# A change to a kernel

A Trainium2 kernel in Tile for eight cores. Each change is traced through the code before it is run; then its result is given, and at the end why.

## The inputs

From the reference program:

~~~python
D_MODEL = 1024
BATCH = 1
SEQ = 512
DEPTH = 1
N_HEADS_A = 8
HEAD_DIM = 64
N_KV_GROUPS = 2
Q_PER_GROUP = N_HEADS_A // N_KV_GROUPS
D_ATTN = N_HEADS_A * HEAD_DIM
D_KV = N_KV_GROUPS * HEAD_DIM
CMP_BLOCK = 32
CMP_STRIDE = 16
CMP_HIDDEN = 256
SLC_BLOCK = 64
N_SELECT = 16
N_LOCAL = 2
WINDOW = 512
Q_CHUNK = 128
ATTN_SCALE = HEAD_DIM ** -0.5
NEG = -1e30
FORCE_SCORE = 1e4
D_RNN = D_MODEL
N_RNN_BLOCKS = 16
RNN_BLOCK = D_RNN // N_RNN_BLOCKS
CONV_WIDTH = 4
LRU_C = 8.0
D_FF = 4 * D_MODEL
EPS = 1e-6
IN_SIZES = (D_ATTN, D_KV, D_KV, D_KV, D_KV, D_KV, D_KV, N_HEADS_A * 3, D_RNN, D_RNN, D_MODEL, D_MODEL)
IN_SPLITS = tuple(int(v) for v in np.cumsum(IN_SIZES)[:-1])
D_IN = int(sum(IN_SIZES))
kernel_name = "hybrid_nsa_rglru_gated_block"
~~~

The reference program's inputs, by name, type and shape, before any split over the cores:

~~~text
x: bfloat16 [1, 512, 1024]
norm1_w: bfloat16 [1, 1024]
w_in: bfloat16 [1, 1024, 5400]
cmp_pos_k: bfloat16 [1, 32, 64]
cmp_pos_v: bfloat16 [1, 32, 64]
cmp_k_w1: bfloat16 [1, 2048, 256]
cmp_k_w2: bfloat16 [1, 256, 64]
cmp_v_w1: bfloat16 [1, 2048, 256]
cmp_v_w2: bfloat16 [1, 256, 64]
conv_w: bfloat16 [1, 4, 1024]
conv_b: bfloat16 [1, 1024]
lru_w_a: bfloat16 [1, 16, 64, 64]
lru_b_a: bfloat16 [1, 1024]
lru_w_i: bfloat16 [1, 16, 64, 64]
lru_b_i: bfloat16 [1, 1024]
lru_lambda: bfloat16 [1, 1024]
w_up_attn: bfloat16 [1, 512, 1024]
w_up_rnn: bfloat16 [1, 1024, 1024]
w_out: bfloat16 [1, 1024, 1024]
norm2_w: bfloat16 [1, 1024]
mlp_w1: bfloat16 [1, 1024, 4096]
mlp_w2: bfloat16 [1, 4096, 1024]
final_norm_w: bfloat16 [1024]
~~~

## The kernel

This version passes the check below.

~~~python
import concourse.bass as bass
import concourse.tile as tile
from concourse import mybir
ALL = ("core_a", "core_b", "hbm")
BF = mybir.dt.bfloat16
F32 = mybir.dt.float32
AF = mybir.ActivationFunctionType
OP = mybir.AluOpType
AX = mybir.AxisListType
NEG = -1e30
EPS = 1e-6
GROUPS = [list(range(8))]
def input_shard_spec():
    return {
        "conv_w": (None, None, ALL),
        "conv_b": (None, ALL),
        "lru_w_a": (None, ALL, None, None),
        "lru_b_a": (None, ALL),
        "lru_w_i": (None, ALL, None, None),
        "lru_b_i": (None, ALL),
        "lru_lambda": (None, ALL),
        "cmp_k_w1": (None, None, ("core_b", "hbm")),
        "cmp_v_w1": (None, None, ("core_b", "hbm")),
        "w_up_attn": (None, None, ALL),
        "w_up_rnn": (None, None, ALL),
        "mlp_w1": (None, None, ALL),
        "mlp_w2": (None, ALL, None),
    }
def kernel(tc, ins, outs):
    nc = tc.nc
    x, out = ins["x"][0], outs[0][0]
    w_in = ins["w_in"][0]
    pid = nc.sync.partition_id()
    grp = pid // 4
    ET = mybir.EngineType
    ordered = {ET.PE, ET.DVE, ET.Activation, ET.Pool, ET.SP}
    with tc.sbuf_pool(name="sb", bufs=1) as sb, tc.psum_pool(name="ps", bufs=1) as psp, tc.manual_schedule(engines=ordered):
        def T(name, shape, dt=BF, tag=None):
            return sb.tile(shape, dt, name=name, tag=tag or name)
        nbuf = {"z": 3, "s": 3, "o": 2}
        def ps(tag, shape=(128, 512), dt=F32):
            return psp.tile(list(shape), dt, name=tag, tag=tag, bufs=nbuf[tag])
        mm = nc.tensor.matmul
        act = nc.scalar.activation
        vts = nc.vector.tensor_scalar
        vtt = nc.vector.tensor_tensor
        stt = nc.vector.scalar_tensor_tensor
        nc.scalar.preload_act_table_set("natural_log_exp_and_others")
        ident = T("ident", [128, 128])
        nc.gpsimd.memset(ident[:], 1.0)
        nc.gpsimd.affine_select(ident[:], ident[:], pattern=[[-1, 128]], compare_op=OP.is_equal, fill=0.0, base=0, channel_multiplier=1)
        powc = T("powc", [128, 1], F32)
        nc.vector.memset(powc[:], -0.5)
        tiny = T("tiny", [128, 1], F32)
        nc.vector.memset(tiny[:], 1e-36)
        xt = T("xt", [128, 4, 1024], tag="B")
        for i in range(4):
            nc.sync.dma_start(out=xt[:, i, :], in_=x[i * 128:(i + 1) * 128, :])
        vecn = T("vecn", [8, 128])
        nc.scalar.dma_start(out=vecn[:], in_=ins["norm1_w"][0].rearrange("(a b) -> a b", b=128))
        vecs = T("vecs", [16, 128])
        for i, t in enumerate((ins["norm2_w"][0], ins["final_norm_w"][:])):
            nc.scalar.dma_start(out=vecs[8 * i:8 * i + 8, :], in_=t.rearrange("(a b) -> a b", b=128))
        vecb = T("vecb", [32, 136])
        nc.gpsimd.dma_start(out=vecb[0:4, 0:128], in_=ins["conv_w"][0])
        for i, k in enumerate(("conv_b", "lru_b_a", "lru_b_i", "lru_lambda")):
            nc.gpsimd.dma_start(out=vecb[4 + i:5 + i, 0:128], in_=ins[k][:, :])
        pos = T("pos", [32, 128])
        nc.gpsimd.dma_start(out=pos[:, 0:64], in_=ins["cmp_pos_k"][0])
        nc.gpsimd.dma_start(out=pos[:, 64:128], in_=ins["cmp_pos_v"][0])
        def wload(dst, col, n):
            nc.sync.dma_start(out=dst, in_=w_in[:, bass.ds(col, n)].rearrange("(j p) c -> p j c", p=128))
        wqk = T("wqk", [128, 8, 2, 64])
        wload(wqk[:, :, 1, :], pid * 128 - grp * 448 + 768, 64)
        wload(wqk[:, :, 0, :], pid * 64, 64)
        wxr = T("wxr", [128, 8, 128])
        wload(wxr[:], pid * 128 + 1304, 128)
        wc = T("wc", [128, 8, 2, 64])
        wload(wc[:, :, 0, :], grp * 64 + 512, 64)
        wload(wc[:, :, 1, :], grp * 64 + 640, 64)
        wgr = T("wgr", [128, 8, 128])
        wload(wgr[:], pid * 128 + 2328, 128)
        wg3 = T("wg3", [128, 8, 3])
        wload(wg3[:], pid * 3 + 1280, 3)
        cw1 = T("cw1", [128, 32, 64])
        wga = T("wga", [128, 8, 128])
        wgb = T("wgb", [128, 8, 128])
        xo = T("xo", [64, 1024])
        wua = T("wua", [128, 8, 128])
        wua_src = ins["w_up_attn"][0].rearrange("(h d) c -> d h c", d=64)
        wur = T("wur", [128, 8, 128])
        wo = T("wo", [128, 8, 1024])
        w1 = T("w1", [128, 8, 512])
        w2 = T("w2", [128, 4, 1024])
        def gate(dst, src):
            nc.vector.tensor_copy(dst, src)
        cw2k = T("cw2k", [128, 4, 128])
        cw2v = T("cw2v", [128, 4, 64])
        wa = T("wa", [128, 128])
        wi = T("wi", [128, 128])
        nc.vector.memset(wa[:], 0.0)
        nc.vector.memset(wi[:], 0.0)
        nc.vector.memset(cw2k[:], 0.0)
        nc.vector.memset(cw2v[:], 0.0)
        for t, k in ((wa, "lru_w_a"), (wi, "lru_w_i")):
            nc.gpsimd.dma_start(out=t[0:64, 0:64], in_=ins[k][0, 0])
            nc.gpsimd.dma_start(out=t[64:128, 64:128], in_=ins[k][0, 1])
        nc.gpsimd.dma_start(out=cw2k[0:64, :, 0:64], in_=ins["cmp_k_w2"][0].rearrange("(j p) c -> p j c", p=64))
        nc.gpsimd.dma_start(out=cw2v[64:128, :, :], in_=ins["cmp_v_w2"][0].rearrange("(j p) c -> p j c", p=64))
        onesd = T("onesd", [128, 128])
        nc.vector.memset(onesd[:], 1.0 / 1024.0)
        g4 = (nc.vector.partition_id() // 4) * 4
        xr = T("xr", [128, 515])
        nc.vector.memset(xr[:, 0:3], 0.0)
        hg = T("hg", [128, 32])
        nc.vector.memset(hg[:], 0.0)
        kcT = T("kcT", [128, 128])
        nc.vector.memset(kcT[:, 32:128], 0.0)
        vecp = ps("o", [128, 24], BF)
        nc.tensor.transpose(vecp[:, 0:8], vecn[:], ident[0:8, 0:8])
        vec = T("vec", [128, 24], F32)
        nc.vector.tensor_copy(vec[:, 0:8], vecp[:, 0:8])
        n1w, n2w, fw = vec[:, 0:8], vec[:, 8:16], vec[:, 16:24]
        junk = T("junk", [128, 1024], tag="gel")
        ssq = T("ssq", [128, 4], F32)
        msq = T("msq", [128, 4], F32)
        rstd = T("rstd", [128, 4], F32)
        rhi, rlo = T("rhi", [128, 4]), T("rlo", [128, 4])
        xnT = T("xnT", [128, 8, 512])
        for h in range(2):
            for i in (2 * h, 2 * h + 1):
                act(junk[:], xt[:, i, :], AF.Square, accum_out=ssq[:, i:i + 1])
            for j2 in range(4):
                tp = ps("z" if j2 % 2 else "s", [128, 2, 256], BF)
                for e in range(2):
                    for i in range(2):
                        j = 2 * j2 + e
                        nc.tensor.transpose(tp[:, e, i * 128:(i + 1) * 128], xt[:, 2 * h + i, j * 128:(j + 1) * 128], ident[:])
                for e in range(2):
                    j = 2 * j2 + e
                    d = xnT[:, j, 256 * h:256 * h + 256]
                    if e == 1 and h == 1 and j2 >= 2:
                        act(d, tp[:, e, :], AF.Copy, scale=n1w[:, j:j + 1])
                    else:
                        nc.vector.tensor_scalar_mul(d, tp[:, e, :], n1w[:, j:j + 1])
                if h == 1 and j2 == 1:
                    vts(msq[:], ssq[:], 1.0 / 1024.0, EPS, op0=OP.mult, op1=OP.add)
                    nc.gpsimd.tensor_tensor(rstd[:], msq[:], powc[:, 0:1].to_broadcast([128, 4]), op=OP.pow)
        nc.vector.tensor_copy(rhi[:], rstd[:])
        vtt(rlo[:], rstd[:], rhi[:], op=OP.subtract)
        rb = T("rb", [128, 512], F32)
        def row_broadcast():
            rbp = ps("s")
            for i in range(4):
                for n, r in enumerate((rhi, rlo)):
                    mm(rbp[:, 128 * i:128 * i + 128], lhsT=r[:, i:i + 1].to_broadcast([128, 128]), rhs=ident[:], start=(n == 0), stop=(n == 1))
            nc.scalar.copy(rb[:], rbp[:])
        def proj(lhs, tag="z"):
            p = ps(tag)
            for j in range(8):
                mm(p[:], lhsT=lhs(j), rhs=xnT[:, j, :], start=(j == 0), stop=(j == 7))
            return p
        def exchange(dst, src, **pattern):
            with tc.collective(replica_groups=GROUPS, shared_outs=[dst], sems=1) as cc:
                (recv,) = cc.sems
                inc = cc.remote_dma_broadcast_einops(dst, src, remote_sem=recv, **pattern)
                cc.wait_inc(recv, inc, acquire=[dst])
        GATHER = dict(repeat="R p f -> S p R f")
        SCATTER = dict(rearrange="R p S f -> S p R f")
        def gelu_x2(dst, xin, sq, inner, th):
            act(sq, xin, AF.Square)
            vts(sq, sq, 0.044715, 1.0, op0=OP.mult, op1=OP.add)
            vtt(inner, xin, sq, op=OP.mult)
            r = act(th, inner, AF.Tanh, scale=0.7978845608028654)
            stt(dst, in0=th, scalar=1.0, in1=xin, op0=OP.add, op1=OP.mult)
            return r
        qkp = ps("z")
        for h in range(2):
            for j in range(8):
                mm(qkp[:, 256 * h:256 * h + 256], lhsT=wqk[:, j, :, :], rhs=xnT[:, j, 256 * h:256 * h + 256], start=(j == 0), stop=(j == 7))
            if h == 0:
                vecq = ps("s", [128, 80], BF)
                nc.tensor.transpose(vecq[:, 0:8], vecb[0:8, 0:128], ident[0:8, 0:8])
                nc.tensor.transpose(vecq[:, 32:64], pos[:], ident[0:32, 0:32])
                nc.tensor.transpose(vecq[:, 64:80], vecs[:], ident[0:16, 0:16])
        row_broadcast()
        vecc = T("vecc", [128, 8], F32)
        nc.vector.tensor_copy(vecc[:], vecq[:, 0:8])
        posT = T("posT", [128, 32])
        nc.vector.tensor_copy(posT[:], vecq[:, 32:64])
        nc.vector.tensor_copy(vec[:, 8:24], vecq[:, 64:80])
        cvw, cvb, ba, bi, lam = vecc[:, 0:4], vecc[:, 4:5], vecc[:, 5:6], vecc[:, 6:7], vecc[:, 7:8]
        sp8 = T("sp8", [128, 6], F32)
        nc.vector.tensor_scalar_mul(sp8[:, 0:1], lam, -1.0)
        vtt(sp8[:, 1:2], lam, sp8[:, 0:1], op=OP.min)
        act(sp8[:, 2:3], sp8[:, 1:2], AF.Exp)
        act(sp8[:, 3:4], sp8[:, 2:3], AF.Ln, bias=1.0)
        nc.scalar.preload_act_table_set("exp_and_others")
        cvd = T("cvd", [128, 4, 128])
        for i in range(4):
            nc.gpsimd.tensor_scalar_mul(cvd[:, i, :], ident[:], cvw[:, i:i + 1])
        qT = T("qT", [128, 512])
        vtt(qT[:], qkp[:], rb[:], op=OP.mult)
        kvA = T("kvA", [64, 8, 512], tag="D")
        exchange(kvA[:], qT[64:128, :], **GATHER)
        gate(cw1[:, 0, 0:1], qT[:, 0:1])
        for lo, k in ((0, "cmp_k_w1"), (64, "cmp_v_w1")):
            nc.sync.dma_start(out=cw1[lo:lo + 64, :, :], in_=ins[k][0].rearrange("(a d) h -> d a h", d=64))
        wload(wga[:], pid * 128 + 3352, 128)
        wload(wgb[:], pid * 128 + 4376, 128)
        xrp = proj(lambda j: wxr[:, j, :])
        stt(sp8[:, 4:5], in0=sp8[:, 0:1], scalar=0.0, in1=sp8[:, 3:4], op0=OP.max, op1=OP.add)
        nc.vector.tensor_scalar_mul(sp8[:, 5:6], sp8[:, 4:5], -4.0)
        nc.vector.tensor_scalar_mul(sp8[:, 4:5], sp8[:, 4:5], 4.0)
        cpos, cneg = sp8[:, 4:5], sp8[:, 5:6]
        hb = T("hb", [128, 2], F32)
        nc.vector.tensor_scalar_mul(hb[:, 0:1], ba, 0.5)
        nc.vector.tensor_scalar_mul(hb[:, 1:2], bi, 0.5)
        vtt(xr[:, 3:515], xrp[:], rb[:], op=OP.mult)
        cp = proj(lambda j: wc[:, j, :, :])
        xcp = ps("z")
        for i in range(4):
            mm(xcp[:], lhsT=cvd[:, i, :], rhs=xr[:, i:i + 512], start=(i == 0), stop=(i == 3))
        kcvc = T("kcvc", [128, 512])
        vtt(kcvc[:], cp[:], rb[:], op=OP.mult)
        xcb = T("xcb", [128, 512])
        act(xcb[:], xcp[:], AF.Identity, bias=cvb)
        kT = [T("ks", [128, 512]), T("kw", [128, 512])]
        vaug = T("vaug", [128, 4, 2, 65])
        hgl = T("hgl", [128, 4, 128])
        vcaug = T("vcaug", [128, 65])
        nc.gpsimd.memset(kT[0][64:128, :], 0.0)
        nc.gpsimd.memset(kT[1][64:128, :], 0.0)
        mk = T("mk", [128, 128])
        nc.gpsimd.memset(mk[:], 0.0)
        nc.gpsimd.affine_select(mk[:], mk[:], pattern=[[-1, 128]], compare_op=OP.is_ge, fill=NEG, base=0, channel_multiplier=1)
        mt = T("mt", [128, 128])
        nc.gpsimd.memset(mt[:], 0.0)
        nc.gpsimd.affine_select(mt[:], mt[:], pattern=[[1, 128]], compare_op=OP.is_ge, fill=NEG, base=0, channel_multiplier=-1)
        nc.gpsimd.memset(vaug[:, :, :, 64:65], 1.0)
        nc.gpsimd.memset(hgl[:], 0.0)
        nc.gpsimd.memset(vcaug[:, 64:65], 1.0)
        mtc = T("mtc", [128, 512])
        nc.gpsimd.memset(mtc[:], 0.0)
        nc.gpsimd.affine_select(mtc[:], mtc[:], pattern=[[1, 512]], compare_op=OP.is_ge, fill=NEG, base=-31, channel_multiplier=-16)
        mkc = T("mkc", [128, 4, 31])
        nc.gpsimd.memset(mkc[:], 0.0)
        nc.gpsimd.affine_select(mkc[:], mkc[:], pattern=[[128, 4], [-16, 31]], compare_op=OP.is_ge, fill=NEG, base=-31, channel_multiplier=1)
        grp_ = proj(lambda j: wgr[:, j, :])
        rp, ip = ps("z"), ps("z")
        mm(rp[:], lhsT=wa[:], rhs=xcb[:], start=True, stop=True)
        mm(ip[:], lhsT=wi[:], rhs=xcb[:], start=True, stop=True)
        tr, ti_ = T("tr", [128, 512], F32), T("ti", [128, 512], F32)
        u, av, bv = T("u", [128, 512], F32), T("av", [128, 512], F32), T("bv", [128, 512], F32)
        gr, g1, g2, g3 = (T(n, [128, 512], F32, tag=n) for n in ("gr", "g1", "g2", "g3"))
        gel = T("gel", [128, 512], F32)
        kb = T("kb", [128, 31, 32])
        vd = T("vd", [128, 512])
        def load_kb(hf):
            vtt(kb[:, :, hf * 16:hf * 16 + 16],
                kcvc[:, hf * 16:hf * 16 + 496].rearrange("p (n s) -> p n s", s=16),
                posT[:, hf * 16:hf * 16 + 16].unsqueeze(1).to_broadcast([128, 31, 16]), op=OP.add)
        for a in range(2):
            nc.vector.tensor_copy(kT[a][0:64, :], kvA[:, bass.ds(g4 + 2 * a, 1), :].squeeze(1))
        load_kb(0)
        load_kb(1)
        for a in range(2):
            nc.vector.tensor_copy(vd[64 * a:64 * a + 64, :], kvA[:, bass.ds(g4 + 2 * a + 1, 1), :].squeeze(1))
        vtt(gr[:], grp_[:], rb[:], op=OP.mult)
        act(tr[:], rp[:], AF.Tanh, scale=0.5, bias=hb[:, 0:1])
        act(av[:], tr[:], AF.Exp, scale=cneg, bias=cneg)
        act(u[:], tr[:], AF.Tanh, scale=cpos, bias=cpos)
        act(g1[:], gr[:], AF.Square)
        negm = T("negm", [128, 3, 4])
        scm = T("scm", [128, 4, 31], F32)
        acc = T("acc", [128, 3, 2, 64], F32)
        att = T("att", [128, 4, 64])
        attT = [T("attT0", [128, 128]), T("attT1", [128, 128])]
        den = T("den", [128, 2, 3, 2], F32)
        def row_max(a, qi):
            nk = 128 * (qi + 1)
            sp = ps("s")
            mm(sp[:, 0:nk], lhsT=qT[:, qi * 128:(qi + 1) * 128], rhs=kT[a][:, 0:nk], start=True, stop=False)
            mm(sp[:, nk - 128:nk], lhsT=ident[:], rhs=mk[:], start=False, stop=True)
            nc.vector.tensor_reduce(negm[:, a, qi:qi + 1], sp[:, 0:nk], axis=AX.X, op=OP.max, negate=True)
        def minus_max(dst, a, q0, q1, stop):
            for qi in range(q0 // 128, q1 // 128):
                o = qi * 128 - q0
                mm(dst[:, o:o + 128], lhsT=negm[:, a, qi:qi + 1].to_broadcast([128, 128]), rhs=ident[:], start=False, stop=stop and o + q0 + 128 == q1)
        row_max(0, 0)
        row_max(1, 0)
        row_max(0, 1)
        row_max(1, 1)
        hk, hv = ps("o", [128, 31]), ps("o", [128, 31])
        for a in range(32):
            for t, lo in ((hk, 0), (hv, 64)):
                mm(t[lo:lo + 64, :], lhsT=cw1[lo:lo + 64, a, :], rhs=kb[lo:lo + 64, :, a], start=(a == 0), stop=(a == 31), tile_position=(lo, lo))
        hx = T("hx", [128, 31], F32)
        hsq, hin, hth = (T(n, [128, 31], F32) for n in ("hsq", "hin", "hth"))
        nc.vector.tensor_copy(hx[0:64, :], hk[0:64, :])
        nc.vector.tensor_copy(hx[64:128, :], hv[64:128, :])
        act(hsq[:], hx[:], AF.Square)
        act(ti_[:], ip[:], AF.Tanh, scale=0.5, bias=hb[:, 1:2])
        row_max(0, 2)
        vts(hsq[:], hsq[:], 0.044715, 1.0, op0=OP.mult, op1=OP.add)
        vtt(hin[:], hx[:], hsq[:], op=OP.mult)
        act(hth[:], hin[:], AF.Tanh, scale=0.7978845608028654)
        vts(g1[:], g1[:], 0.044715, 1.0, op0=OP.mult, op1=OP.add)
        stt(hg[:, 0:31], in0=hth[:], scalar=1.0, in1=hx[:], op0=OP.add, op1=OP.mult)
        hgA = T("hgA", [128, 8, 32])
        exchange(hgA[:], hg[:], **GATHER)
        gate(wur[:, 0, 0:1], hg[:, 0:1])
        vtt(g2[:], gr[:], g1[:], op=OP.mult)
        gp = ps("z", [128, 4, 4])
        for i in range(4):
            for j in range(8):
                mm(gp[:, i, 0:3], lhsT=xnT[:, j, i * 128:(i + 1) * 128], rhs=wg3[:, j, :], start=(j == 0), stop=(j == 7))
        act(bv[:], av[:], AF.Square)
        act(g3[:], g2[:], AF.Tanh, scale=0.7978845608028654)
        row_max(1, 2)
        vtp = ps("z", [128, 4, 128], BF)
        for i in range(4):
            nc.tensor.transpose(vtp[:, i, :], vd[:, 128 * i:128 * i + 128], ident[:])
        nc.scalar.copy(vaug[:, :, :, 0:64], vtp[:].rearrange("p i (a d) -> p i a d", a=2))
        for c in range(2):
            nc.sync.dma_start(out=xo[32 * c:32 * c + 32, :], in_=x[bass.ds(pid * 32 + 256 * c, 32), :])
        for lo in (0, 64):
            nc.sync.dma_start(out=wua[lo:lo + 64, :, :], in_=wua_src)
        nc.sync.dma_start(out=wur[:], in_=ins["w_up_rnn"][0].rearrange("(j p) c -> p j c", p=128))
        def load_wo(q):
            nc.sync.dma_start(out=wo[:, 2 * q:2 * q + 2, :], in_=ins["w_out"][0, 256 * q:256 * q + 256, :].rearrange("(j p) c -> p j c", p=128))
        def load_w1(q):
            nc.sync.dma_start(out=w1[:, 4 * q:4 * q + 4, :], in_=ins["mlp_w1"][0, 512 * q:512 * q + 512, :].rearrange("(j p) c -> p j c", p=128))
        def load_w2(q):
            nc.sync.dma_start(out=w2[:, 2 * q:2 * q + 2, :], in_=ins["mlp_w2"][0, 256 * q:256 * q + 256, :].rearrange("(j p) c -> p j c", p=128))
        load_wo(0)
        load_wo(1)
        load_wo(2)
        nc.gpsimd.tensor_scalar_add(ti_[:], ti_[:], 1.0)
        nc.gpsimd.tensor_tensor(ti_[:], ti_[:], xcb[:], op=OP.mult)
        nc.gpsimd.tensor_scalar_add(g3[:], g3[:], 1.0)
        nc.gpsimd.tensor_tensor(gel[:], g3[:], gr[:], op=OP.mult)
        gt = T("gt", [128, 4, 3], F32)
        gates = T("gates", [128, 3, 4], F32)
        vtt(gt[:], gp[:, :, 0:3], rstd[:].unsqueeze(2).to_broadcast([128, 4, 3]), op=OP.mult)
        act(gt[:], gt[:], AF.Tanh, scale=0.5)
        nc.scalar.preload_act_table_set("natural_log_exp_and_others")
        stt(u[:], in0=bv[:], scalar=1.0, in1=u[:], op0=OP.add, op1=OP.mult)
        act(bv[:], u[:], AF.Ln, scale=0.25, bias=tiny[:])
        act(bv[:], bv[:], AF.Exp, scale=0.5)
        gas, gbs = T("gas", [128, 512], F32), T("gbs", [128, 512], F32)
        gap = proj(lambda j: wga[:, j, :])
        nc.vector.tensor_copy(hgl[:, :, 0:32], hgA[:, bass.ds(g4, 4), :])
        row_max(0, 3)
        row_max(1, 3)
        kcp = ps("o", [128, 32])
        vcp = ps("o", [128, 64])
        for i in range(4):
            mm(kcp[:], lhsT=cw2k[:, i, :], rhs=hgl[:, i, 0:32], start=(i == 0), stop=(i == 3))
        for i in range(4):
            mm(vcp[:], lhsT=hgl[:, i, :], rhs=cw2v[:, i, :], start=(i == 0), stop=(i == 3))
        nc.vector.tensor_scalar_mul(kcT[:, 0:32], kcp[:], 0.5)
        nc.vector.tensor_scalar_mul(vcaug[:, 0:64], vcp[:], 0.5)
        scp = ps("o", [128, 4, 32])
        for qi in range(4):
            mm(scp[:, qi, 0:31], lhsT=qT[:, qi * 128:(qi + 1) * 128], rhs=kcT[:, 0:31], start=True, stop=True)
        vtt(scm[:], scp[:, :, 0:31], mkc[:], op=OP.add)
        nc.vector.tensor_reduce(negm[:, 2, :], scm[:], axis=AX.X, op=OP.max, negate=True)
        nc.vector.tensor_scalar_min(negm[:, 2, :], negm[:, 2, :], 1e29)
        vts(gates[:, 0:2, :], gt[:, :, 1:3].rearrange("p i g -> p g i"), 0.5, 0.5, op0=OP.mult, op1=OP.add)
        vts(gates[:, 2, :], gt[:, :, 0], 0.5, 0.5, op0=OP.mult, op1=OP.add)
        hs = T("hs", [128, 512], F32)
        rnT = [T("rnT0", [128, 256]), T("rnT1", [128, 256])]
        attA = [T(f"attA{c}", [128, 8, 128]) for c in range(2)]
        rnA = [T(f"rnA{c}", [128, 8, 256]) for c in range(2)]
        def recur(c):
            sl = slice(256 * c, 256 * c + 256)
            nc.vector.tensor_tensor_scan(hs[:, sl], av[:, sl], bv[:, sl], 0.0 if c == 0 else hs[:, 255:256], op0=OP.mult, op1=OP.add)
            stt(rnT[c][:], in0=hs[:, sl], scalar=0.5, in1=gel[:, sl], op0=OP.mult, op1=OP.mult)
            exchange(rnA[c][:], rnT[c][:], **GATHER)
        pT = {}
        def scores(c, a):
            q0, q1 = 256 * c, 256 * c + 256
            for _ in (0,):
                for k0 in range(0, 2 * c + 2, 2):
                    st = ps("s")
                    p = T(f"pT{a}{c}{k0}", [128, 512])
                    off = 0
                    for kbi in (k0, k0 + 1):
                        lo = max(q0, kbi * 128)
                        n = q1 - lo
                        dg = kbi * 128 >= q0
                        mm(st[:, off:off + n], lhsT=kT[a][:, kbi * 128:kbi * 128 + 128], rhs=qT[:, lo:q1], start=True, stop=False)
                        if dg:
                            mm(st[:, off:off + 128], lhsT=ident[:], rhs=mt[:], start=False, stop=False)
                        minus_max(st[:, off:off + n], a, lo, q1, True)
                        pT[a, c, kbi] = (p, off, lo)
                        off += n
                    act(p[:, 0:off], st[:, 0:off], AF.Exp, scale=0.125)
        def scores_cmp(c):
            q0, q1 = 256 * c, 256 * c + 256
            stc = ps("s", [128, 256])
            mm(stc[:], lhsT=kcT[:], rhs=qT[:, q0:q1], start=True, stop=False)
            mm(stc[:], lhsT=ident[:], rhs=mtc[:, q0:q1], start=False, stop=False)
            minus_max(stc, 2, q0, q1, True)
            pTc = T(f"pTc{c}", [128, 256])
            act(pTc[:], stc[:], AF.Exp, scale=0.125)
            return pTc
        def values(c, o):
            for a in range(2):
                for i in range(2):
                    qi = 2 * c + i
                    for kbi in range(qi + 1):
                        p, off, lo = pT[a, c, kbi]
                        b = off + qi * 128 - lo
                        mm(o[:, a, i, :], lhsT=p[:, b:b + 128], rhs=vaug[:, kbi, a, :], start=(kbi == 0), stop=(kbi == qi))
        def values_cmp(c, o, pTc):
            for i in range(2):
                mm(o[:, 2, i, :], lhsT=pTc[:, i * 128:(i + 1) * 128], rhs=vcaug[:], start=True, stop=True)
        def combine(c, o):
            nc.vector.tensor_scalar_max(den[:, c], o[:, :, :, 64], 1e-20)
            nc.vector.reciprocal(den[:, c], den[:, c])
            vtt(den[:, c], den[:, c], gates[:, :, 2 * c:2 * c + 2], op=OP.mult)
            vtt(acc[:], o[:, :, :, 0:64], den[:, c].unsqueeze(3).to_broadcast([128, 3, 2, 64]), op=OP.mult)
            vtt(acc[:, 0], acc[:, 0], acc[:, 1], op=OP.add)
            vtt(att[:, 2 * c:2 * c + 2, :], acc[:, 0], acc[:, 2], op=OP.add)
        def transposed(c):
            atp = ps("s", [128, 128], BF)
            nc.tensor.transpose(atp[:], att[:, 2 * c:2 * c + 2, :], ident[:])
            nc.vector.tensor_copy(attT[c][:], atp[:])
            exchange(attA[c][:], attT[c][:], **GATHER)
        scores(0, 0)
        scores(0, 1)
        vtt(bv[:], bv[:], ti_[:], op=OP.mult)
        recur(0)
        pTc0 = scores_cmp(0)
        gbp = proj(lambda j: wgb[:, j, :])
        scores(1, 0)
        o0 = ps("o", [128, 3, 2, 65])
        values(0, o0)
        values_cmp(0, o0, pTc0)
        scores(1, 1)
        pTc1 = scores_cmp(1)
        vtt(gas[:], gap[:], rb[:], op=OP.mult)
        recur(1)
        combine(0, o0)
        transposed(0)
        o1 = ps("o", [128, 3, 2, 65])
        values(1, o1)
        values_cmp(1, o1, pTc1)
        gate(wo[:, 6, 0:1], attT[0][:, 0:1])
        load_wo(3)
        vtt(gbs[:], gbp[:], rb[:], op=OP.mult)
        combine(1, o1)
        transposed(1)
        gate(w1[:, 0, 0:1], attT[1][:, 0:1])
        load_w1(0)
        act(gas[:], gas[:], AF.Tanh, scale=0.5)
        act(gbs[:], gbs[:], AF.Tanh, scale=0.5)
        xop = ps("s", [128, 8, 64], BF)
        for j in range(8):
            nc.tensor.transpose(xop[:, j, :], xo[:, j * 128:(j + 1) * 128], ident[0:64, 0:64])
        xoT = T("xoT", [128, 8, 64], F32)
        nc.scalar.copy(xoT[:], xop[:])
        m1, m2 = T("m1", [128, 512], F32, tag="g1"), T("m2", [128, 512], F32, tag="g2")
        mg, mgA = [T(f"mg{c}", [128, 8, 32]) for c in range(2)], [T(f"mgA{c}", [128, 8, 32]) for c in range(2)]
        x2b, x2 = [T(f"x2b{c}", [128, 256]) for c in range(2)], [T(f"x2{c}", [128, 8, 32], F32) for c in range(2)]
        x2A = [T(f"x2A{c}", [128, 8, 256]) for c in range(2)]
        r2 = T("r2", [128, 2, 32], F32)
        def up(c):
            t0 = 256 * c
            upr = ps("z", [128, 256])
            for j in range(8):
                mm(upr[:], lhsT=wur[:, j, :], rhs=rnA[c][:, j, :], start=(j == 0), stop=(j == 7))
            ups = [ps("z", [128, 128]), ps("z", [128, 128])]
            for h in range(8):
                for b in range(2):
                    mm(ups[b][:], lhsT=wua[64 * b:64 * b + 64, h, :], rhs=attA[c][64 * b:64 * b + 64, h, :], start=(h == 0), stop=(h == 7))
            stt(m2[:, t0:t0 + 256], in0=gbs[:, t0:t0 + 256], scalar=1.0, in1=upr[:], op0=OP.add, op1=OP.mult)
            for b in range(2):
                s = slice(t0 + 128 * b, t0 + 128 * b + 128)
                stt(m1[:, s], in0=gas[:, s], scalar=1.0, in1=ups[b][:], op0=OP.add, op1=OP.mult)
            vtt(mg[c][:].rearrange("p s t -> p (s t)"), m1[:, t0:t0 + 256], m2[:, t0:t0 + 256], op=OP.add)
            exchange(mgA[c][:], mg[c][:], **SCATTER)
            if c == 0:
                gate(w1[:, 4, 0:1], mg[0][:, 0, 0:1])
                load_w1(1)
        def resid(c):
            x2p = ps("o", [128, 8, 32])
            for d in range(8):
                for j in range(8):
                    mm(x2p[:, d, :], lhsT=wo[:, j, d * 128:(d + 1) * 128], rhs=mgA[c][:, j, :], start=(j == 0), stop=(j == 7))
            stt(x2[c][:], in0=x2p[:], scalar=0.5, in1=xoT[:, :, 32 * c:32 * c + 32], op0=OP.mult, op1=OP.add)
            vtt(x2b[c][:].rearrange("p (d t) -> p d t", t=32), x2[c][:], n2w.unsqueeze(2).to_broadcast([128, 8, 32]), op=OP.mult)
            exchange(x2A[c][:], x2b[c][:], **GATHER)
            if c == 0:
                gate(w2[:, 0, 0:1], x2b[0][:, 0:1])
                load_w2(0)
                load_w2(1)
            sq2 = T(f"sq2{c}", [128, 8, 32])
            act(sq2[:], x2[c][:], AF.Square)
            msp = ps("o", [128, 32])
            for d in range(8):
                mm(msp[:], lhsT=onesd[:], rhs=sq2[:, d, :], start=(d == 0), stop=(d == 7))
            nc.vector.tensor_scalar_add(r2[:, c, :], msp[:], EPS)
            nc.vector.reciprocal(r2[:, c, :], r2[:, c, :])
        yA = [T(f"yA{c}", [128, 8, 256]) for c in range(2)]
        def mlp(c, between):
            x2v = x2A[c][:].rearrange("p r (d t) -> p d r t", t=32)
            h2 = []
            for i2 in range(2):
                hp = ps("z", [128, 2, 256])
                for i in range(2):
                    for j in range(8):
                        mm(hp[:, i, :], lhsT=w1[:, j, (2 * i2 + i) * 128:(2 * i2 + i + 1) * 128], rhs=x2v[:, j], start=(j == 0), stop=(j == 7))
                rl = T(f"rl{i2}{c}", [128, 512], F32, tag=("tr", "u")[i2])
                nc.vector.tensor_scalar_max(rl[:], hp[:].rearrange("p a b -> p (a b)"), 0.0)
                h2.append(T(f"h2{i2}{c}", [128, 2, 256]))
                act(h2[i2][:].rearrange("p a b -> p (a b)"), rl[:], AF.Square)
            between()
            yin = T(f"yin{c}", [128, 8, 256], tag="D" if c else "B")
            for d2 in range(4):
                yp = ps("s", [128, 2, 256])
                for e in range(2):
                    d = 2 * d2 + e
                    for i in range(4):
                        mm(yp[:, e, :], lhsT=w2[:, i, d * 128:(d + 1) * 128], rhs=h2[i // 2][:, i % 2, :], start=(i == 0), stop=(i == 3))
                src = yp[:].rearrange("p e (s t) -> p s e t", t=32)
                dst = yin[:].rearrange("p s (d t) -> p s d t", t=32)[:, :, 2 * d2:2 * d2 + 2, :]
                if d2 % 2 == 0:
                    nc.vector.tensor_copy(dst, src)
                else:
                    nc.scalar.copy(dst, src)
            exchange(yA[c][:], yin[:], **SCATTER)
        oA = T("oA", [128, 2, 8, 256], tag="xnT")
        def final(c):
            ysp = ps("o", [128, 8, 32])
            for r in range(8):
                mm(ysp[:].rearrange("p d t -> p (d t)"), lhsT=ident[:], rhs=yA[c][:, r, :], start=(r == 0), stop=(r == 7))
            x3, y3 = T(f"x3{c}", [128, 8, 32]), T(f"y3{c}", [128, 8, 32], F32)
            vtt(y3[:], ysp[:], r2[:, c, :].unsqueeze(1).to_broadcast([128, 8, 32]), op=OP.mult)
            vtt(x3[:], y3[:], x2[c][:], op=OP.add)
            sq3 = T(f"sq3{c}", [128, 8, 4, 32], tag=("ti", "av")[c])
            act(sq3[:], x3[:].unsqueeze(2).to_broadcast([128, 8, 4, 32]), AF.Square)
            opp = ps("o", [128, 2, 128])
            for d in range(8):
                j = d // 2
                mm(opp[32 * j:32 * j + 32, d % 2, :], lhsT=x3[:, d, :], rhs=dfw[:, d, :], start=True, stop=True, tile_position=(0, 32 * j))
            stp = ps("s", [128, 1])
            for d in range(8):
                mm(stp[:], lhsT=sq3[:, d, :, :], rhs=onesd[:, 0:1], start=(d == 0), stop=(d == 7))
            s3 = T(f"s3{c}", [128, 2], F32)
            nc.vector.tensor_scalar_add(s3[:, 0:1], stp[:], EPS)
            nc.gpsimd.tensor_tensor(s3[:, 1:2], s3[:, 0:1], powc[:, 0:1], op=OP.pow)
            ob = T(f"ob{c}", [128, 256])
            nc.vector.tensor_scalar_mul(ob[:], opp[:].rearrange("p a b -> p (a b)"), s3[:, 1:2])
            exchange(oA[:, c], ob[:], **GATHER)
            dst = out[256 * c:256 * c + 256, :].rearrange("(r t) (j f) -> j t r f", t=32, f=256)
            for j in range(4):
                nc.sync.dma_start(out=dst[j], in_=oA[32 * j:32 * j + 32, c])
        dfw = T("dfw", [128, 8, 128], tag="gel")
        for d in range(8):
            nc.gpsimd.tensor_scalar_mul(dfw[:, d, :], ident[:], fw[:, d:d + 1])
        up(0)
        up(1)
        resid(0)
        resid(1)
        mlp(0, lambda: None)
        mlp(1, lambda: final(0))
        final(1)
~~~

## The check

Each version is built for the chip and then run in the instruction-level simulator with its race detector on. The run must end, and the outputs must be finite and agree with the reference within bounds. A version can fail by a data race, a semaphore race, a deadlock, NaN or inf, wrong values, a read of memory that it has not written, or a refusal by the build. The simulator fills memory that was never written with NaN and refuses most reads of bytes that still belong to an earlier tile. Tile gives a tile its slot at its first write; tiles of one tag take their slots in the order in which the code first writes them, while other ready work may be reordered; a deadlock over slots is found when the kernel is built. The race detector takes semaphore waits and drains, with what follows from them, as order. Queue order serves between TensorE's matmuls and transposes, except in the row-tile case below; on another engine it does not order a compute instruction's write after an earlier compute instruction's read, whatever the distance. It also counts as data races, when nothing orders them, two engines on one PSUM bank and 32-partition quadrant, reads included; two matmuls from different row tiles of one tiling mode into one bank and quadrant; and two Pool instructions in which different Q7 cores both read or both write the same 16 partitions, the cores being counted from each operand's start partition. A wait on an engine's compute instruction covers its earlier compute instructions. Most reads of SBUF or PSUM bytes last written under another tensor's name are refused, padding included.

## Change 1, to the kernel above

~~~diff
--- before.py
+++ after.py
@@ -51,6 +51,8 @@
         nc.gpsimd.affine_select(ident[:], ident[:], pattern=[[-1, 128]], compare_op=OP.is_equal, fill=0.0, base=0, channel_multiplier=1)
         powc = T("powc", [128, 1], F32)
         nc.vector.memset(powc[:], -0.5)
+        epsc = T("epsc", [128, 1], F32)
+        nc.vector.memset(epsc[:], EPS)
         tiny = T("tiny", [128, 1], F32)
         nc.vector.memset(tiny[:], 1e-36)
         xt = T("xt", [128, 4, 1024], tag="B")
@@ -246,6 +248,9 @@
         mkc = T("mkc", [128, 4, 31])
         nc.gpsimd.memset(mkc[:], 0.0)
         nc.gpsimd.affine_select(mkc[:], mkc[:], pattern=[[128, 4], [-16, 31]], compare_op=OP.is_ge, fill=NEG, base=-31, channel_multiplier=1)
+        dfw = T("dfw", [128, 8, 128])
+        for d in range(8):
+            nc.gpsimd.tensor_scalar_mul(dfw[:, d, :], ident[:], fw[:, d:d + 1])
         grp_ = proj(lambda j: wgr[:, j, :])
         rp, ip = ps("z"), ps("z")
         mm(rp[:], lhsT=wa[:], rhs=xcb[:], start=True, stop=True)
@@ -457,6 +462,7 @@
         load_w1(0)
         act(gas[:], gas[:], AF.Tanh, scale=0.5)
         act(gbs[:], gbs[:], AF.Tanh, scale=0.5)
+        nc.scalar.preload_act_table_set("natural_log_exp_and_others")
         xop = ps("s", [128, 8, 64], BF)
         for j in range(8):
             nc.tensor.transpose(xop[:, j, :], xo[:, j * 128:(j + 1) * 128], ident[0:64, 0:64])
@@ -504,67 +510,79 @@
                 mm(msp[:], lhsT=onesd[:], rhs=sq2[:, d, :], start=(d == 0), stop=(d == 7))
             nc.vector.tensor_scalar_add(r2[:, c, :], msp[:], EPS)
             nc.vector.reciprocal(r2[:, c, :], r2[:, c, :])
-        yA = [T(f"yA{c}", [128, 8, 256]) for c in range(2)]
-        def mlp(c, between):
+        yA = [[T("yA0", [128, 8, 256])], [T(f"yA1{h}", [128, 8, 128]) for h in range(2)]]
+        h2 = [[T(f"h2{i}{c}", [128, 256]) for i in range(4)] for c in range(2)]
+        def mlp_up(c):
             x2v = x2A[c][:].rearrange("p r (d t) -> p d r t", t=32)
-            h2 = []
             for i2 in range(2):
                 hp = ps("z", [128, 2, 256])
                 for i in range(2):
                     for j in range(8):
                         mm(hp[:, i, :], lhsT=w1[:, j, (2 * i2 + i) * 128:(2 * i2 + i + 1) * 128], rhs=x2v[:, j], start=(j == 0), stop=(j == 7))
-                rl = T(f"rl{i2}{c}", [128, 512], F32, tag=("tr", "u")[i2])
-                nc.vector.tensor_scalar_max(rl[:], hp[:].rearrange("p a b -> p (a b)"), 0.0)
-                h2.append(T(f"h2{i2}{c}", [128, 2, 256]))
-                act(h2[i2][:].rearrange("p a b -> p (a b)"), rl[:], AF.Square)
-            between()
-            yin = T(f"yin{c}", [128, 8, 256], tag="D" if c else "B")
-            for d2 in range(4):
-                yp = ps("s", [128, 2, 256])
-                for e in range(2):
-                    d = 2 * d2 + e
+                    rl = T(f"rl{c}{i2}{i}", [128, 256], F32, tag=("tr", "u")[i])
+                    act(rl[:], hp[:, i, :], AF.Relu)
+                    vtt(h2[c][2 * i2 + i][:], rl[:], rl[:], op=OP.mult)
+        def mlp_down(c, h):
+            n = 32 if h is None else 16
+            t0 = 0 if h is None else 16 * h
+            yin = T(f"yin{c}{h}", [128, 8, 8 * n], tag=("B", "D")[c] if h is None else f"yin{h}")
+            nd = 512 // (8 * n)
+            for d2 in range(8 // nd):
+                yp = ps("s", [128, nd, 8 * n])
+                for e in range(nd):
+                    d = nd * d2 + e
                     for i in range(4):
-                        mm(yp[:, e, :], lhsT=w2[:, i, d * 128:(d + 1) * 128], rhs=h2[i // 2][:, i % 2, :], start=(i == 0), stop=(i == 3))
-                src = yp[:].rearrange("p e (s t) -> p s e t", t=32)
-                dst = yin[:].rearrange("p s (d t) -> p s d t", t=32)[:, :, 2 * d2:2 * d2 + 2, :]
-                if d2 % 2 == 0:
-                    nc.vector.tensor_copy(dst, src)
-                else:
-                    nc.scalar.copy(dst, src)
-            exchange(yA[c][:], yin[:], **SCATTER)
+                        rhs = h2[c][i][:].rearrange("p (r t) -> p r t", t=32)[:, :, t0:t0 + n]
+                        mm(yp[:, e, :], lhsT=w2[:, i, d * 128:(d + 1) * 128], rhs=rhs, start=(i == 0), stop=(i == 3))
+                    if e % 2 == 1:
+                        src = yp[:, e - 1:e + 1, :].rearrange("p e (s t) -> p s e t", t=n)
+                        dst = yin[:].rearrange("p s (d t) -> p s d t", t=n)[:, :, d - 1:d + 1, :]
+                        if (d // 2) % 2 == 0:
+                            nc.vector.tensor_copy(dst, src)
+                        else:
+                            nc.scalar.copy(dst, src)
+            exchange(yA[c][h or 0][:], yin[:], **SCATTER)
         oA = T("oA", [128, 2, 8, 256], tag="xnT")
+        x3 = [T(f"x3{c}", [128, 8, 32]) for c in range(2)]
+        sq3 = [T(f"sq3{c}", [128, 8, 32]) for c in range(2)]
+        def final_sum(c, h):
+            n = 32 if h is None else 16
+            t0 = 0 if h is None else 16 * h
+            ysp = ps("o", [128, 8, n])
+            for r in range(8):
+                mm(ysp[:].rearrange("p d t -> p (d t)"), lhsT=ident[:], rhs=yA[c][h or 0][:, r, :], start=(r == 0), stop=(r == 7))
+            y3 = T(f"y3{c}{h}", [128, 8, n], F32)
+            vtt(y3[:], ysp[:], r2[:, c, t0:t0 + n].unsqueeze(1).to_broadcast([128, 8, n]), op=OP.mult)
+            vtt(x3[c][:, :, t0:t0 + n], y3[:], x2[c][:, :, t0:t0 + n], op=OP.add)
+            act(sq3[c][:, :, t0:t0 + n], x3[c][:, :, t0:t0 + n], AF.Square)
         def final(c):
-            ysp = ps("o", [128, 8, 32])
-            for r in range(8):
-                mm(ysp[:].rearrange("p d t -> p (d t)"), lhsT=ident[:], rhs=yA[c][:, r, :], start=(r == 0), stop=(r == 7))
-            x3, y3 = T(f"x3{c}", [128, 8, 32]), T(f"y3{c}", [128, 8, 32], F32)
-            vtt(y3[:], ysp[:], r2[:, c, :].unsqueeze(1).to_broadcast([128, 8, 32]), op=OP.mult)
-            vtt(x3[:], y3[:], x2[c][:], op=OP.add)
-            sq3 = T(f"sq3{c}", [128, 8, 4, 32], tag=("ti", "av")[c])
-            act(sq3[:], x3[:].unsqueeze(2).to_broadcast([128, 8, 4, 32]), AF.Square)
             opp = ps("o", [128, 2, 128])
             for d in range(8):
                 j = d // 2
-                mm(opp[32 * j:32 * j + 32, d % 2, :], lhsT=x3[:, d, :], rhs=dfw[:, d, :], start=True, stop=True, tile_position=(0, 32 * j))
+                mm(opp[32 * j:32 * j + 32, d % 2, :], lhsT=x3[c][:, d, :], rhs=dfw[:, d, :], start=True, stop=True, tile_position=(0, 32 * j))
             stp = ps("s", [128, 1])
             for d in range(8):
-                mm(stp[:], lhsT=sq3[:, d, :, :], rhs=onesd[:, 0:1], start=(d == 0), stop=(d == 7))
+                mm(stp[:], lhsT=sq3[c][:, d, :].unsqueeze(1).to_broadcast([128, 4, 32]), rhs=onesd[:, 0:1], start=(d == 0), stop=(d == 7))
             s3 = T(f"s3{c}", [128, 2], F32)
-            nc.vector.tensor_scalar_add(s3[:, 0:1], stp[:], EPS)
-            nc.gpsimd.tensor_tensor(s3[:, 1:2], s3[:, 0:1], powc[:, 0:1], op=OP.pow)
+            act(s3[:, 0:1], stp[:], AF.Ln, bias=epsc[:])
+            act(s3[:, 1:2], s3[:, 0:1], AF.Exp, scale=-0.5)
             ob = T(f"ob{c}", [128, 256])
             nc.vector.tensor_scalar_mul(ob[:], opp[:].rearrange("p a b -> p (a b)"), s3[:, 1:2])
             exchange(oA[:, c], ob[:], **GATHER)
             dst = out[256 * c:256 * c + 256, :].rearrange("(r t) (j f) -> j t r f", t=32, f=256)
             for j in range(4):
-                nc.sync.dma_start(out=dst[j], in_=oA[32 * j:32 * j + 32, c])
-        dfw = T("dfw", [128, 8, 128], tag="gel")
-        for d in range(8):
-            nc.gpsimd.tensor_scalar_mul(dfw[:, d, :], ident[:], fw[:, d:d + 1])
+                (nc.sync, nc.scalar)[j % 2].dma_start(out=dst[j], in_=oA[32 * j:32 * j + 32, c])
         up(0)
         up(1)
         resid(0)
         resid(1)
-        mlp(0, lambda: None)
-        mlp(1, lambda: final(0))
+        mlp_up(0)
+        mlp_down(0, None)
+        mlp_up(1)
+        final_sum(0, None)
+        mlp_down(1, 0)
+        final(0)
+        mlp_down(1, 1)
+        final_sum(1, 0)
+        final_sum(1, 1)
         final(1)
~~~

### Trace

1. The hunks in order.
   - `epsc`: a new `[128,1]` F32 tile, set by a DVE memset.
   - `dfw`: moved up beside `mkc`, with its own tag instead of `gel`, written by Pool.
   - A third `preload_act_table_set` after the two gate Tanhs.
   - `yA` becomes one tile for c=0 and two half tiles for c=1; `h2` becomes eight `[128,256]` tiles.
   - `mlp` is split into `mlp_up` (tag z; `rl` in tr and u) and `mlp_down(c, h)` (tag s; `yin` in B, yin0, yin1).
   - `final` is split into `final_sum` (tag o) and `final`; `sq3` loses its materialised copies, and the Pool pow becomes Ln then Exp.
   - Output DMAs alternate between SP and ACT, and the calls at the end are reordered.

2. Space. Growth per partition: `dfw` 2048, two `yin` halves 4096, two `sq3` 1024, `epsc` 32 padded, about 7.2 KB. `yA` stays 8192, `h2` 4096, `y3` 2048. Summing the old tiles (`wo` 16384; `w1`, `w2`, `xnT`, B, D, the `rnA` pair and the `x2A` pair 8192 each; and the rest) gives about 185 KB, so the new total is near 192,400 bytes. The Trainium skill's SBUF page leaves about 208 KiB, 212,992 bytes. It fits with some 20 KB spare. PSUM tags remain 3+3+2 banks, and the largest new tile is `[128,4,128]` F32, 2048 bytes.

3. Does `dfw` read `fw` before it exists? `fw` is `vec[:, 16:24]`, written by `nc.vector.tensor_copy(vec[:, 8:24], vecq[:, 64:80])`, which stands before the `cvd` Pool loop and so well before the new place. `ident` is older still. Pool waits for that DVE copy, and the copy depends on a transpose of `vecs`, not on any later Pool work. No cycle arises. `final` finds the name in the same function, and the `gel` tag keeps only `junk` and `gel`.

4. `mlp_up`, c=0, i2=0. Eight matmuls fill `hp[:, 0, :]`, then ACT runs `act(rl[:], hp[:, i, :], AF.Relu)` while TensorE's next group goes to `hp[:, 1, :]`. Both are in one 2 KiB bank and all quadrants: is this a bank conflict? They are accesses to one PSUM tile by two engines, and Tile's dependency tracking orders any same-bank pair of engines within a tensor, so the i=1 matmul waits for the Relu. The i=1 `start` clears `has_written` bits over the bank, but the i=0 group is complete and data stay, as the Trainium skill's PSUM page says. The cost is time only.

5. `rl` slots. First writes go tr, u, tr, u per call, four per call. The third write in tr waits for the DVE product that reads the first, and that product needs only the Relu before it. The former tiles `tr` and `u` were last read by activations in the recurrence. `rl` is fully written before it is read, at 1024 of 2048 bytes. Relu then `rl*rl` in fp32 equals the old max then Square.

6. `mlp_down(0, None)`: n=32, nd=2, four trips. At e=1, d is 1, 3, 5, 7; `d // 2` is 0 to 3, alternating DVE and ACT as before. `yin` is `[128,8,256]` in B, whose `xt` readers ended early.
   `mlp_down(1, 0)`: n=16, nd=4, two trips. Columns of `h2` are (r, t), since `x2v[:, j]` is (r, t). The slice `[:, :, 0:16]` gives 8×16=128 columns, matching `yp[:, e, :]`. For d2=0: e=1, d=1 copies e 0..1 into d slots 0..1 by DVE; e=3, d=3 copies e 2..3 into 2..3 by ACT. For d2=1: d=5 and d=7 fill 4..7. All 8×128 elements are written. For h=1, t0=16 takes the rest.

7. In the half form DVE reads `yp[:, 0:2]` while TensorE has `yp[:, 2:4]` still to write in the same bank. Does that collide? It is the case of step 4: within one tile the e=2 matmul is held for the DVE copy, and the ACT copy is held for the e=3 matmul. DVE and ACT are thus separated through TensorE. e=0 and e=1 are finished groups when e=2 clears the bits.

8. Exchange. `yA[c][h or 0]`: None gives `yA[0][0]`, 0 gives `yA[1][0]`, 1 gives `yA[1][1]`. Source and destination are both `[128,8,128]` for the halves, so `R p S f -> S p R f` holds with f=128=(d,t). Each destination has its own slot with no earlier tile. One more collective exists; every core emits the same order.

9. `final_sum(1, 0)`: `ysp` is `[128,8,16]`, rhs 128 columns; `r2[:, 1, 0:16]` and `x2[1][:, :, 0:16]` match. `x3` and `sq3` columns 0..15 are written, and h=1 writes 16..31. `final(1)` follows both, so no unwritten column is read. For c=0 one call writes all 32. `r2` and `x2` come from `resid`.

10. `stp`: the lhsT is `sq3[c][:, d, :]` broadcast to `[128,4,32]`, a step-0 dimension outside a unit one, 128 columns in order (j, t). That equals the old four copies, and rows line up with `opp` rows 32j+t. Step-0 stationary operands already appear in `row_broadcast`, and the partition step is untouched.

11. Ln and Exp: `ln(stp + EPS)`, then `exp(-0.5 * …)`, gives the inverse root. `epsc` is written at the start, `s3` is F32, and the ACT write-then-read is semaphored by Tile. Functions after the preload are Copy, Square, Relu, Ln and Exp; the set holds exp and ln, and no Tanh follows. The error is far below bf16 rounding.

12. Can the ACT output DMA block? In `final(0)` ACT waits for the `oA[:, 0]` exchange, which needs every core's `ob0`. `ob0` needs work printed earlier on each core, and the later ACT copies of `mlp_down(1, 1)` are not needed for it. `oA` takes the `xnT` slot, last read by the `wgb` projection. A plain DMA is legal from ACT, and issuing from two queues makes disjoint writes of `out`. PSUM tag o runs ysp, opp, ysp, ysp, opp, each freed by readers that come before the next need.

13. Weighing. The riskiest new accesses are the part-bank reads of `hp` and `yp` between matmul groups. They are closed because each pair lies inside one tile, which Tile serialises by bank. Indices, slots, space and order of collectives all hold. The forecast is a pass, with remaining doubt over the extra collective and the broadcast weight operand.

Verdict before the run: it passes the check (chance of passing: 82 in 100).

### Result

The version was refused by the build.

~~~text
AssertionError: matmul: the stationary operand (lhsT) lowers to [[256, 128], [0, 4], [1, 32]], which must be a [K, M] pattern with exactly one free dimension (got 3 dims including the partition dim); slice or rearrange lhsT so its free dims merge (the compiler back end: "RHS AP can only have one free dimension")
~~~

## Trying a fix

The message refuses a matmul whose stationary operand has three dimensions. The pattern [[256, 128], [0, 4], [1, 32]] is that of `sq3[c][:, d, :].unsqueeze(1).to_broadcast([128, 4, 32])`: 256 elements per partition of `[128, 8, 32]`, then step 0 count 4 and step 1 count 32, which cannot merge. The change's `mm(stp[:], ...)` line set it off. Step 10 likened it to `row_broadcast`, whose operand has only one free dimension. This repair supplies 128 adjacent columns holding four copies of the 32 squares. So `sq3` becomes `[128, 8, 4, 32]`, and the Square of `final_sum` writes the copies through a broadcast input, for its own token columns. The tags `ti` and `av` serve as before the change. The other stationary operands, `x3[c][:, d, :]` included, have one free dimension.

~~~diff
--- before.py
+++ after.py
@@ -545,5 +545,5 @@
         oA = T("oA", [128, 2, 8, 256], tag="xnT")
         x3 = [T(f"x3{c}", [128, 8, 32]) for c in range(2)]
-        sq3 = [T(f"sq3{c}", [128, 8, 32]) for c in range(2)]
+        sq3 = [T(f"sq3{c}", [128, 8, 4, 32], tag=("ti", "av")[c]) for c in range(2)]
         def final_sum(c, h):
             n = 32 if h is None else 16
@@ -555,5 +555,5 @@
             vtt(y3[:], ysp[:], r2[:, c, t0:t0 + n].unsqueeze(1).to_broadcast([128, 8, n]), op=OP.mult)
             vtt(x3[c][:, :, t0:t0 + n], y3[:], x2[c][:, :, t0:t0 + n], op=OP.add)
-            act(sq3[c][:, :, t0:t0 + n], x3[c][:, :, t0:t0 + n], AF.Square)
+            act(sq3[c][:, :, :, t0:t0 + n], x3[c][:, :, t0:t0 + n].unsqueeze(2).to_broadcast([128, 8, 4, n]), AF.Square)
         def final(c):
             opp = ps("o", [128, 2, 128])
@@ -563,5 +563,5 @@
             stp = ps("s", [128, 1])
             for d in range(8):
-                mm(stp[:], lhsT=sq3[c][:, d, :].unsqueeze(1).to_broadcast([128, 4, 32]), rhs=onesd[:, 0:1], start=(d == 0), stop=(d == 7))
+                mm(stp[:], lhsT=sq3[c][:, d, :, :], rhs=onesd[:, 0:1], start=(d == 0), stop=(d == 7))
             s3 = T(f"s3{c}", [128, 2], F32)
             act(s3[:, 0:1], stp[:], AF.Ln, bias=epsc[:])
~~~

The `[4, 32]` part is now contiguous and merges into one free dimension of 128, as in the passing kernel. Each `sq3` takes 2048 bytes, the size of `ti` and `av`, whose last readers are the `bv` product and the scan, both earlier; the separate 1024 bytes vanish. The two half writes of `sq3[1]` cover all columns before `final(1)`. The build stopped early, so the extra collective, the reordered tail or the ACT output DMAs may still hide a fault. Chance of passing: 82 in 100.

The patched version passed the check.

The run confirms that the build accepts the contiguous `[128, 8, 4, 32]` operand, and that its slots in `ti` and `av` and the half writes hold in the simulator; the patched version was not run on a chip. The patch cures the fault for the check. It gives up the part of the change that dropped the written copies: Square fills four again. No other printed stationary operand needs mending.

## Why change 1 failed

The rule, stated by the message, is that a stationary operand is a `[K, M]` pattern with exactly one free dimension. Two free dimensions of several elements each merge only when the outer step equals the inner step times its count, here 32; a broadcast's step of 0 in front of a nonzero step never equals that. Before the change the written copies in `sq3[:, d, :, :]` had steps 32 and 1 with counts 4 and 32, which merge into `[1, 128]`.

On a chip. The build refuses this version, so no program exists and nothing reaches a chip.

The trace in hindsight. Step 10 went wrong. It met the right line and closed it with "Step-0 stationary operands already appear in `row_broadcast`". There the operand is `r[:, i:i + 1].to_broadcast([128, 128])`: the sliced dimension has size 1, so the broadcast leaves one free dimension, `[0, 128]`. `minus_max` has the same form. The step itself wrote "128 columns in order (j, t)" but assumed that any 128 columns are a legal M, without forming the step and count list. The `[128, 4, 32]` in the printed line, set against the old contiguous `sq3`, showed two free dimensions that cannot merge; that one is the limit comes from the message.

Step 3's "the `gel` tag keeps only `junk` and `gel`" is right. The trace's other doubt, the extra collective, stands in the patched version too, which passed. Step 1's "A third `preload_act_table_set`" miscounts: the kernel before the change already has three such calls, so the added one is the fourth; nothing in the result turns on it.

To carry over. When a materialised, replicated matmul weight is replaced by a broadcast view, write out the stationary operand's steps and counts and check that all free dimensions merge into one; a broadcast of a single column does, a broadcast in front of a dimension of several elements with a nonzero step does not.
